# A change to a kernel

A Trainium2 kernel in raw Bass. Each change is traced through the code before it is run; then its result is given, and at the end why.

## The inputs

From the reference program:

~~~python
D_MODEL = 2048
BATCH = 1
SEQ = 256
DEPTH = 1
GRID_W = 64
CTX_LEN = 256
MIX_W = D_MODEL
GDN_W = MIX_W // 2
HYENA_W = MIX_W - GDN_W
GDN_HEADS = 8
GDN_HEAD_DIM = GDN_W // GDN_HEADS
GDN_CONV = 5
GDN_CHUNK = 64
HYENA_CONV = 3
HYENA_EMB = 33
HYENA_FILTER_W = 64
HYENA_DECAY_TARGET = 1e-2
HYENA_FAST_PCT = 0.3
HYENA_SLOW_PCT = 1.5
D_FF = ((8 * D_MODEL // 3 + 255) // 256) * 256
EPS = 1e-6
COL_K = 0
COL_V = COL_K + GDN_W
COL_Q = COL_V + GDN_W
COL_BETA = COL_Q + GDN_W
COL_Z = COL_BETA + 4 * GDN_HEADS
COL_HY = COL_Z + GDN_W
IN_COLS = COL_HY + 3 * HYENA_W
kernel_name = "hybrid_gdn_hyena_prefix_dit_block"
~~~

The reference program's inputs, by name, type and shape:

~~~text
x: float32 [1, 256, 2048]
c: float32 [1, 2048]
ctx: float32 [1, 256, 2048]
c_ctx: float32 [2048]
w_mod: float32 [1, 2048, 12288]
b_mod: float32 [1, 12288]
norm_pre_mix: float32 [1, 2048]
norm_post_mix: float32 [1, 2048]
norm_pre_ffn: float32 [1, 2048]
norm_post_ffn: float32 [1, 2048]
w_in: float32 [1, 2048, 7200]
conv_qkv: float32 [1, 5, 3072]
a_log: float32 [1, 2, 8]
dt_bias: float32 [1, 2, 8]
gdn_norm: float32 [1, 128]
conv_hy: float32 [1, 3, 3072]
conv_hy_b: float32 [1, 3072]
filt_w1: float32 [1, 33, 64]
filt_b1: float32 [1, 64]
filt_freq1: float32 [1, 64]
filt_w2: float32 [1, 64, 64]
filt_b2: float32 [1, 64]
filt_freq2: float32 [1, 64]
filt_w3: float32 [1, 64, 64]
filt_b3: float32 [1, 64]
filt_freq3: float32 [1, 64]
filt_w4: float32 [1, 64, 2048]
hyena_bias: float32 [1, 1024]
w_out: float32 [1, 2048, 2048]
w_gate: float32 [1, 2048, 5632]
w_up: float32 [1, 2048, 5632]
w_down: float32 [1, 5632, 2048]
~~~

## The kernel

This version passes the check below. Parts that the changes do not touch are left out, as marked.

~~~python
from contextlib import ExitStack
import numpy as np
import concourse.bass as bass
from concourse import mybir
F32 = mybir.dt.float32
F32R = mybir.dt.float32r
BF16 = mybir.dt.bfloat16
I32 = mybir.dt.int32
ALU = mybir.AluOpType
ACT = mybir.ActivationFunctionType
P = 128
D = 2048
KT_N = D // P
SEQ = 256
TOK = 512
# ... lines 16 to 31 left out
LEVELS = (1, 2, 4, 8, 16, 32, 64)
RAW_SLOTS, SPLIT_SLOTS = 3, 2
RAW_OF_4 = [0, 1, 2, 1]
class Phase:
    def __init__(self, name, n, iters, raw=None, split=None, joined=False, loads=None):
        self.name, self.n, self.iters, self.joined = name, n, iters, joined
        self.loads = loads or [1] * n
        self.raw = raw or [j % RAW_SLOTS for j in range(n)]
        self.split = split or [j % SPLIT_SLOTS for j in range(n)]
class Stream:
    def __init__(self, phases):
        self.phases, base = {p.name: p for p in phases}, 0
        raw, split = [], []
# ... lines 45 to 51 left out
    def tile(self, p, i, j):
        return p.base + p.n * i + j
# ... lines 54 to 66 left out
    def at(self, t):
        p = next(p for p in reversed(list(self.phases.values())) if t >= p.base)
        return p, (t - p.base) // p.n, (t - p.base) % p.n
# ... lines 70 to 84 left out
        before = sum(1 for t in range(p.base) if self.raw[t] == s)
# ... lines 86 to 90 left out
def host_constants():
# ... lines 92 to 96 left out
    blocks = np.stack([np.where((i // s) % 2 == 0, i >= j, i <= j) for s in LEVELS[1:]])
# ... lines 98 to 103 left out
    C, S = np.cos(t * w), np.sin(t * w)
# ... lines 105 to 118 left out
def build(nc, A, out):
    ctx = ExitStack()
    with ctx:
        base0 = (nc.sbuf_base + 63) // 64 * 64
        KB = 1024
        def at(name, kb, shape, dt=F32):
            return nc.alloc_sbuf_tensor_at(name, shape, dt, offset=base0 + int(kb * KB))
        def sem(name):
            return ctx.enter_context(nc.semaphore(name))
        hh = at("h_hi", 0, [P, KT_N, TOK], F32R)
        hl = at("h_lo", 32, [P, KT_N, TOK], F32R)
# ... lines 130 to 140 left out
        modc = at("mod", 128, [P, 2, 96])
        bmod = at("bmod", 128.75, [P, 96])
# ... lines 143 to 168 left out
        bA, bM, bY, bDT, bD, bBeta = (at(n, G0_ + 1 + 2 * q, [P, NCHUNK, P])
                                      for q, n in enumerate(("A", "M", "YT", "DT", "D", "beta_rows")))
# ... lines 171 to 181 left out
        rqe = at("q_scales", 205.3125, [P, 4])
        ssb = at("sumsq_o", 205.375, [P, 4, 2])
        xc = at("xc", 156, [P, KT_N, TOK])
        xsq = [at(f"x_sq{u}", kb, [P, 4, TOK]) for u, kb in enumerate((188, 148))]
        rr = at("rms", 192, [P, 3, TOK])
# ... lines 187 to 192 stand in the diff
        macc_h = at("w_mod_sum_h", 80, [P, 512])
        mpiece_h = [at(f"w_mod_piece_h{s}", 82 + 2 * s, [P, 512]) for s in range(3)]
        macc_o = at("w_mod_sum_o", 148, [P, 4, 512])
        mtile_o = [at(f"w_mod_tile_o{s}", 188 + 8 * s, [P, TILE]) for s in range(2)]
        macc_d = at("w_mod_sum_d", 22, [P, 512])
        mpiece_d = [at(f"w_mod_piece_d{s}", 24 + 2 * s, [P, 512]) for s in range(4)]
        gb = at("gate_rows", 158.0625, [P, 2, TOK])
# ... lines 200 to 209 left out
        kri = at("k_re_im", 32, [P, KT_N, TOK])[:, :, SEQ:]
# ... lines 211 to 231 left out
        dn = at("down_out", 0, [P, 2, D])
        dsq = at("down_sq", 16, [P, 2, 512])
        r3 = at("rms3", 21, [P, 4, 2])
        dss = at("down_sumsq", 21.0625, [P, 4, 2])
        rdiag = at("rms_diagonal", 20, [P, 2, P])
# ... lines 237 to 243 stand in the diff
        W0, W = Phase("out0", 2, 1), Phase("out", 14, 1)
        Fa0 = Phase("ffa0", 4, 1, [2, 0, 1, 2], [0, 2, 1, 0])
# ... lines 246 to 257 stand in the diff
               "ffa0": in_order("w_ff_t", Fa0, 0), "ffa": in_order("w_ff_t", Fa, 4),
               "ffb": in_order("w_ff_t", Fb, 24)}
        DNK = 11
        kri_d = nc.dram_tensor("k_re_im_spilled", (P, KT_N, SEQ), F32, kind="Internal").ap()
        landed = [sem(f"raw_landed{s}") for s in range(RAW_SLOTS)]
        hi_ready, lo_ready, w_used = sem("w_hi_ready"), sem("w_lo_ready"), sem("w_tile_used")
        head_consts_in = sem("head_consts_in")
        c_in, consts_in, res_in, stored = sem("c_in"), sem("consts_in"), sem("res_in"), sem("stored")
        x_in = [sem(f"x_in{j}") for j in range(4)]
        cs_ready, cs_act, xsq_done, xsum_done, xn_done = sem("c_ready"), sem("c_act"), sem("x_squared"), sem("x_summed"), sem("x_normed")
        xsq_used, xsum_rows = sem("x_sq_used"), sem("x_sum_rows")
        mod_landed = [sem(f"mod_landed{s}") for s in range(len(mraw))]
        lev_in, rates_in, rates_pe, win_ready = sem("lev_in"), sem("window_rates_in"), sem("window_rates_spread"), sem("window_ready")
        mod_used, rows_out, rows_t, mod_cols = sem("mod_tile_used"), sem("mod_rows_out"), sem("mod_rows_t"), sem("mod_cols")
        mpiece_landed, mtile_landed, dpiece_landed = ([sem(f"mod_{n}_landed{s}") for s in range(c)]
                                                      for n, c in (("head", 3), ("out", 2), ("down", 4)))
        first_landed, first_used = [sem(f"mod_first_landed{j}") for j in range(4)], sem("mod_first_used")
# ... lines 275 to 280 stand in the diff
        beta_rows, att_done = sem("beta_rows"), sem("attention_done")
        scan_pe, scan_act, scan_dve = ([sem(f"scan_{n}_{m}") for m in "fb"] for n in ("pe", "act", "dve"))
        o_pe, o_act, o_dve = sem("o_pe"), sem("o_act"), sem("o_dve")
        filt_in, filt_in2, fl_pe, fl_act, fl_dve = (sem("filter_mlp_in"), sem("filter_in"), sem("filter_pe"), sem("filter_act"),
                                                    sem("filter_dve"))
        filt_zero = sem("filter_first_back_tap_zero")
        filt_pad, filt_in_w = sem("filter_rows_padded"), sem("filter_inner_weights_in")
        kri_out, kri_in, dft_in = sem("k_re_im_stored"), sem("k_re_im_back"), sem("dft_back")
        hy_u, hy_p, hy_b, hy_y = sem("hyena_transformed"), sem("hyena_products"), sem("hyena_back"), sem("hyena_out")
        y_hi, y_lo, mix_hi, mix_lo = sem("hyena_hi"), sem("hyena_lo"), sem("mix_hi_ready"), sem("mix_lo_ready")
        wo_free, wo_sq, wo_sum, post1 = sem("out_bank_free"), sem("out_sq"), sem("out_sq_used"), sem("res_done")
        r_ln, r_exp, r_done, h2_s = sem("rms2_log_ready"), sem("rms2_first_ready"), sem("rms2_ready"), sem("h2_scaled")
        s2_sq, s2_sum, h2_f, h2_hi, h2_lo = sem("res_sq"), sem("res_sq_used"), sem("h2_f32"), sem("h2_hi"), sem("h2_lo")
        ff_half, ff_gate = sem("ff_half_out"), sem("ff_gate_summed")
        ff_silu, ff_act, ff_hi, ff_lo = sem("ff_silu"), sem("ff_act"), sem("ff_hi"), sem("ff_lo")
        dn_free, dn_sq, dn_y, dn_r = sem("down_banks_free"), sem("down_sq"), sem("down_last_out"), sem("down_rms_ready")
        dn_t, fin = sem("down_turned"), sem("result_ready")
        LV = range(1, 7)
        STEPS = {"ip": ["tok", "dec", "dT", "kT", "qT", "kk", "u"] + [x for l in LV for x in (f"DN{l}", f"Y{l}", f"UT{l}") if x != "DN1"],
                 "ia": ["lf0", "lf1", "vt", "sq", "e1", "e2", "qn", "kT", "qT", "qe"] + [x for l in LV for x in (f"X{l}", f"Y{l}") if x != "X1"],
                 "iv": ["hv", "nr", "kt", "A", "U0", "D1", "ag"] + [x for l in LV for x in (f"M{l}", f"DT{l}", f"D{l}") if x != "D1"] + ["Z"],
                 "sp": ["z0", "s0", "k1", "z1", "s1", "k2", "z2", "s2", "k3", "z3"],
# ... lines 303 to 318 left out
        def w_sp(e, d, h, name):
            wait_step(e, scan_pe[d], "sp", h, name)
# ... lines 321 to 324 left out
        def w_op(e, h, name):
            wait_step(e, o_pe, "op", h, name)
        def w_ov(e, h, name):
            wait_step(e, o_dve, "ov", h, name)
# ... lines 329 to 335 stand in the diff
        def piece_landed(pairs, u, k):
            s = piece_slot(u, k)
            return 16 * (PAIR_USES[s] * pairs + sum(piece_slot(0, q) == s for q in range(16)) * u
                         + sum(piece_slot(u, q) == s for q in range(k + 1)))
# ... lines 340 to 345 left out
        def bc(a, n=P):
            return a.unsqueeze(2).broadcast_to([a.shape[0], a.shape[1], n])
        def mid(a, m=NCHUNK):
            return a.unsqueeze(1).broadcast_to([a.shape[0], m, a.shape[1]])
        IDN, TRI, ONES = sq[:, 0], (sq[:, 1], sq[:, 2]), sq[:, 3]
        hvv = [t[:].rearrange("p (t c d) -> p t c d", t=7, c=NCHUNK) for t in hv]
        BETA, HALF_BETA, EG, NEG_BETA_EG, E_REM, E_LAST, BETA_GAP = range(7)
        X, Y, Z, F, OO = G[0], G[1], G[2], (G[3], G[4]), G[5]
# ... lines 354 to 374 left out
        def split_hi(e, p, i, j):
            e.wait_ge(landed[p.raw[j]], st.landed(p, i, j))
            e.copy(whi[p.split[j]][:], raw[p.raw[j]][:]).then_inc(hi_ready, 1)
        def split_lo(e, p, i, j):
            e.wait_ge(hi_ready, st.tile(p, i, j) + 1)
            e.tensor_tensor(wlo[p.split[j]][:], raw[p.raw[j]][:], whi[p.split[j]][:].bitcast(F32),
                            ALU.subtract).then_inc(lo_ready, 1)
        def refill(e, split, p, i, j):
            e.wait_ge(w_used, st.tile(p, i, j) + 1)
            for u in st.refill(p, i, j):
                split(e, *u)
        def tile_done(e, p, i, j):
            e.wait_ge(w_used, st.tile(p, i, j) + 1)
        def upper_ready(e, p, i, j):
            e.wait_ge(hi_ready, st.tile(p, i, j) + 1)
        def lower_ready(e, p, i, j):
            e.wait_ge(lo_ready, st.tile(p, i, j) + 1)
        def tile_ready(e, p, i, j):
            upper_ready(e, p, i, j)
            lower_ready(e, p, i, j)
        def mm3(e, o, s, kk, xh, xl, first, last):
            a, b = whi[s][:, kk * P:(kk + 1) * P], wlo[s][:, kk * P:(kk + 1) * P]
            e.matmul(o, a, xh, start=first, stop=False)
            e.matmul(o, a, xl, start=False, stop=False)
            return e.matmul(o, b, xh, start=False, stop=last)
# ... lines 400 to 531 left out
        def uh_pe(pe, h, taps):
            pe.wait_ge(taps_done, taps)
            for t in range(2):
                last = pe.transpose(OO[:, at_chunk(2 + t)], cx1[:, at_chunk(t)], IDN)
# ... lines 536 to 538 left out
        def head_piece(pe, p, i, j, kind, k0, k1):
            n, b = TOK if kind in "kv" else SEQ, O[p.split[j] % 2]
            if k0 == 0:
                wait_count(pe, evac, tile_number(p, i, j) - 1)
            if p is H0 and kind in "kv":
                if k0 == 0:
                    tile_ready(pe, p, i, j)
                for k in range(k0, k1):
                    last = mm3(pe, b[:, :n], p.split[j], k, hh[:, k, :n], hl[:, k, :n], k == 0, k == KT_N - 1)
            else:
                last = mm_term(pe, b[:, :n], p, i, j, lambda k: hh[:, k, :n], lambda k: hl[:, k, :n], 3 * k0, 3 * k1)
            if k1 == KT_N:
                last.then_inc(w_used, 1)
        def filter_mlp_pe(pe, l):
            if l:
                pe.wait_ge(fl_act, l)
# ... lines 555 to 604 left out
        def first_out_piece(pe, j, q):
            s = W0.split[j]
            if q == 0:
                tile_ready(pe, W0, 0, j)
                pe.wait_ge(evac, tile_number(W0, 0, j) - 1)
# ... lines 610 to 616 left out
            if q == 3:
                last.then_inc(w_used, 1)
# ... lines 619 to 657 left out
        def tail_pe(pe):
# ... lines 659 to 678 left out
            uh(); pr(0); scan("z0"); pr(1); scan("s0"); inv("tok"); scan("k1"); pr(2); scan("z1"); inv("dec"); scan("s1")
# ... lines 680 to 684 left out
            scan2("k1"); hu(2); scan2("z1"); pr(25); scan2("s1"); pr(26); hb(0); pr(27); scan2("k2"); pr(28); hu(3); pr(29)
# ... lines 686 to 689 left out
        def _(pe):
            def chunk(m, *between):
                for j in range(4):
                    t = 4 * m + j
                    s = MOD_SLOT[t]
                    pe.wait_ge(mod_landed[s], 16 * MOD_SLOT[:t + 1].count(s))
                    if j == 0 and m >= 2:
                        pe.wait_ge(rows_out, m - 1)
                    if t == 28:
                        pe.wait_ge(fl_act, 11)
                    for kk in range(4):
                        last = pe.matmul(mod_bank(m)[32 * kk:32 * kk + 32, :], cpad[:, 4 * j + kk],
                                         mraw[s][:, kk * 512:(kk + 1) * 512], start=(j == 0), stop=(j == 3))
                    last.then_inc(mod_used, 1)
                    if j == 0 and m:
                        rows_to_columns(m - 1)
                    if j < len(between):
                        between[j]()
            def rows_to_columns(m):
                pe.wait_ge(rows_out, m + 1)
# ... lines 710 to 724 stand in the diff
                    last = pe.matmul(G[0][32 * kk:32 * kk + 32, :], ONES[:, 0:32], xsq[j % 2][:, kk], start=(j == 0), stop=(j == 3))
                last.then_inc(xsq_used, 1)
            def squares_sum():
                pe.wait_ge(xsum_rows, 1)
                pe.matmul(G[2][:, :], ONES, rr[:, 2], start=True, stop=True).then_inc(xsum_done, 1)
# ... lines 730 to 750 left out
            def spectra(n0, n1):
                for n in range(n0, n1):
                    spectrum(n)
            def k_part(k0, k1):
                head_piece(pe, H0, 0, 0, "k", k0, k1)
            def v_part(k0, k1):
                head_piece(pe, H0, 0, 1, "v", k0, k1)
            def q_part(k0, k1):
                head_piece(pe, H0, 0, 2, "q", k0, k1)
# ... lines 760 to 762 left out
            mlp(1)
            pe.wait_ge(cs_ready, 1)
            chunk(0, lambda: (squares(0), squares(1), mlp(2)), lambda: (squares(2), spin(2), taps_(0, 3)),
                  lambda: (squares(3), squares_sum(), taps_(3, 8)))
# ... lines 767 to 781 stand in the diff
            first_chunk(1)
            gates_pe(pe, 3)
            q_part(4, 8)
            first_chunk(2)
# ... lines 786 to 788 left out
            head_pe(pe, Hf, 0, 0, 0, 0)
            for i in range(H.iters):
                head_pe(pe, H, i, 0, 2 * i + 1, 1)
                head_pe(pe, H, i, 6, 2 * i + 2, 0)
            tail_pe(pe)
            def out_tile(j):
                pe.wait_ge(wo_free, j + 3)
                mm_term(pe, O[j % 2][:, :SEQ], W, 0, j, lambda k: mh[:, k], lambda k: ml[:, k], 0, 3 * KT_N).then_inc(w_used, 1)
# ... lines 797 to 800 left out
            def keep_warm(n):
                for _ in range(n):
                    pe.matmul(G[5][:, 0:P], ONES, IDN, start=True, stop=True)
            sum_squares(0, 0, True)
            for j in range(W.n):
# ... lines 806 to 823 left out
            def ff_tiles(p, i, m0, j0=0):
                for j in range(j0, 4):
                    b = (O[0], O[1], G[2], G[3])[j]
                    pe.wait_ge(hi_ready, st.tile(p, i, j) + 1)
# ... lines 828 to 830 left out
                    pe.wait_ge(lo_ready, st.tile(p, i, j) + 1)
                    for k in range(KT_N):
                        last = mm_lower(pe, b, p.split[j], k, h2h[:, k], k == KT_N - 1)
                    last.then_inc(w_used, 1)
            tile_ready(pe, Fa0, 0, 1)
            pe.wait_ge(ff_act, 1)
            for k in range(KT_N):
                pe.wait_ge(h2_lo, k + 1)
                for j in range(2):
                    last = mm_pair(pe, O[j], Fa0.split[j], k, h2[:, k], h2h[:, k], k == 0, k == KT_N - 1)
                    if k == KT_N - 1:
                        last.then_inc(w_used, 1)
# ... lines 843 to 847 left out
            for i in range(DN.iters):
                for j in range(DN.n):
# ... lines 850 to 864 left out
                    last.then_inc(w_used, 1)
# ... lines 866 to 926 left out
        def scan_act_(act, h, u, step):
# ... lines 928 to 934 left out
            for d in BOTH:
# ... lines 936 to 939 left out
                if n >= 2:
                    act.copy(vt[d][:, 1], F[d][:, at_chunk(0)]).then_inc(scan_act[d], 1)
        def uh_act(act, h):
            act.wait_ge(uh_t, h + 1)
            act.copy(utok[:, :, bass.ds(h * P, P)], OO[:, 2 * P:4 * P].rearrange("p (t n) -> p t n", t=2)).then_inc(uh_out, 1)
# ... lines 945 to 947 left out
        def filter_evac(act, q):
            part, f, n = q // 4, (q // 2) % 2, q % 2
            act.wait_ge(fl_pe, 12 + q)
            act.copy(kri_f[part][:, f, 2 * n:2 * n + 2], G[3 + q % 3][:, :].rearrange("p (c n) -> p c n", c=2)).then_inc(fl_act, 1)
        @block.scalar
        def _(act):
            act.dma_start(fw[0:EMB, 0:FW], A["filt_w1"]).then_inc(filt_in, 16)
            act.dma_start(fm[0:EMB, 3], A["c_pos"]).then_inc(filt_in, 16)
            act.dma_start(fv[:], A["filt_v"]).then_inc(filt_in, 16)
            act.dma_start(wrates[:], A["c_rates"]).then_inc(rates_in, 16)
            act.dma_start(fw[0:FW, 3 * FW:3 * FW + 2 * HY_CH], A["filt_w4"]).then_inc(filt_in2, 16)
            act.wait_ge(c_in, 32)
            act.activation(cvec[:, 1], cvec[:, 0], ACT.Tanh, scale=0.5).then_inc(cs_act, 1)
            act.dma_start(hb0[:], A["hyena_bias"]).then_inc(filt_in2, 16)
            act.dma_start(dft_f[:], A["c_dft"][:, 0:2]).then_inc(filt_in2, 16)
# ... lines 963 to 967 left out
            def rows_evac(m):
# ... lines 969 to 971 left out
                act.copy(rows[:], mod_bank(m)[:, :]).then_inc(rows_out, 1)
            def h_part(i):
                act.wait_ge(scal_ready, i + 1)
                for k in range(4 * i, 4 * i + 4):
                    act.activation(xc[:, k, 0:SEQ], xc[:, k, 0:SEQ], ACT.Identity, bias=modc[:, 0, k:k + 1],
                                   scale=scal[:, 0, 0, k:k + 1])
                act.drain()
                for k in range(4 * i, 4 * i + 4):
                    act.wait_ge(hx_ready, k + 1)
                    act.copy(hh[:, k], xc[:, k]).then_inc(h_hi, 1)
            def squares(j):
# ... lines 983 to 985 left out
                act.activation(xsq[j % 2][:], xc[:, 4 * j:4 * j + 4], ACT.Square).then_inc(xsq_done, 1)
# ... lines 987 to 993 left out
            act.wait_ge(xsq_used, 4)
            act.activation(rr[:, 2], G[0][:, :], ACT.Copy, scale=1.0 / 32).then_inc(xsum_rows, 1)
            rows_evac(0)
            rows_evac(1)
# ... lines 998 to 1004 stand in the diff
            filter_evac(act, 4)
            rows_evac(3)
            filter_evac(act, 5)
            act.wait_ge(mod_used, 16)
            split_hi(act, H0, 0, 0)
# ... lines 1010 to 1013 left out
            rows_evac(5)
            act.wait_ge(mod_used, 22)
            split_hi(act, H0, 0, 1)
            h_part(2)
# ... lines 1018 to 1024 stand in the diff
            act.activation(gb[32:48, 0], G[2][32:48, :TOK], ACT.Identity, bias=small[32:48, 1:2])
            act.activation(small[32:48, 4:5], small[32:48, 0:1], ACT.Exp)
            act.drain()
            act.activation(gb[32:48, 1], gb[32:48, 0], ACT.Abs)
# ... lines 1029 to 1032 left out
            def evac_qkv(p, i, j, h, t, middle):
                tile_done(act, p, i, j)
# ... lines 1035 to 1039 left out
                o, s = O[p.split[j] % 2], 1 if t == 2 else 2
                view = o[:, :s * SEQ].rearrange("p (s n) -> p s n", s=s)
                act.copy(pre[:, 0:s, 2:2 + SEQ], view)
                act.activation(silu[t][:], view, ACT.Copy, scale=middle).then_inc(evac, 1)
            def evac_z(p, i, j, h):
                tile_done(act, p, i, j)
                wait_count(act, zs_done, h)
                act.copy(zbuf[:], O[p.split[j]][:, :SEQ]).then_inc(evac, 1)
# ... lines 1048 to 1051 left out
            def evac_hy(p, i, j, taps_before, dst, middle, bias):
                tile_done(act, p, i, j)
                act.wait_ge(taps_done, taps_before)
                o = O[p.split[j]][:, :SEQ]
                act.copy(pre[:, 0, 2:2 + SEQ], o)
# ... lines 1057 to 1067 left out
            def first_act():
                act.wait_ge(w_used, st.tile(H0, 0, 0) + 1)
# ... lines 1070 to 1081 left out
                act.copy(rows[:], G[5][:, :]).then_inc(rows_out, 1)
            def head_act(p, i, j0, g, u):
                def re(t):
                    refill(act, split_hi, p, i, j0 + t)
                def rp():
                    if not (isinstance(g, int) and g == 0):
                        act.wait_ge(w_used, st.tile(p, i, j0))
# ... lines 1089 to 1121 left out
            def tail_act():
# ... lines 1123 to 1150 left out
                def mh_(h0, h1):
                    w_ov(act, h1 - 1, "mix")
                    tile_done(act, HT, 0, HT.n - 1)
                    act.copy(mh[:, h0:h1], mixf[:, h0:h1]).then_inc(mix_hi, 1)
                def yh(c):
                    tile_done(act, HT, 0, HT.n - 1)
                    act.wait_ge(hy_y, c + 1)
                    act.copy(mh[:, 8 + 2 * c:10 + 2 * c], x0[:, 2 * c:2 * c + 2]).then_inc(y_hi, 1)
                act.wait_ge(w_used, st.tile(HT, 0, 0))
# ... lines 1160 to 1182 left out
            def root_guess(summed, sums):
                act.wait_ge(summed, KT_N)
                act.activation(r2[:, 0], sums[:, :SEQ], ACT.Ln, bias=small[:, 9:10], scale=1.0 / D).then_inc(r_ln, 1)
# ... lines 1186 to 1200 left out
            def res_squares(k0, k1):
                act.wait_ge(post1, k1)
                if k1 > 8:
                    act.wait_ge(s2_sum, k1 - 8)
                act.activation(xsq2[:, k0 % 8:(k1 - 1) % 8 + 1], xres[:, k0:k1], ACT.Square).then_inc(s2_sq, 1)
# ... lines 1206 to 1227 left out
            for k in range(KT_N):
                act.wait_ge(h2_f, k + 1)
                act.activation(h2h[:, k], h2f[:, k], ACT.Identity, bias=modc[:, 0, 48 + k:49 + k]).then_inc(h2_hi, 1)
            act.activation(fs[:, 0, 0:1], ONES[:, 0:1], ACT.Silu)
            def ff_act_(p, i, m0):
                for u in range(2):
# ... lines 1234 to 1236 left out
                    act.copy(gs[:, u], gate[:, SEQ:]).then_inc(ff_half, 1)
# ... lines 1238 to 1241 left out
                    act.copy(uh[:, u], up[:, SEQ:]).then_inc(ff_half, 1)
                    refill(act, split_hi, p, i, 2 * u + 1)
                    act.wait_ge(ff_act, m + 3)
                    act.copy(fhi[:, bass.ds(m, 1), :], fa[:, u:u + 1]).then_inc(ff_hi, 1)
# ... lines 1246 to 1264 left out
        mulv, addv, subv = ALU.mult, ALU.add, ALU.subtract
# ... lines 1266 to 1367 left out
        def scan_dve_(v, h, u, step):
# ... lines 1369 to 1377 left out
            if step == "mix":
                w_op(v, h, "tr")
                v.wait_ge(zs_done, h + 1)
                v.scalar_tensor_tensor(out=mixf[:, bass.ds(h, 1), :], in0=F[0][:, 0:SEQ].unsqueeze(1), scalar=small[:, 3:4],
                                       in1=zs[:].unsqueeze(1), op0=mulv, op1=mulv).then_inc(o_dve, 1)
# ... lines 1383 to 1397 left out
            for d in BOTH:
# ... lines 1399 to 1407 left out
                else:
                    w_sp(v, d, h, f"k{n}")
                    last = v.scalar_tensor_tensor(out=vt[d][:, 0], in0=F[d][:, at_chunk(1)],
                                                  scalar=hvv[u][:, NEG_BETA_EG, c, d:d + 1], in1=vt[d][:, 0], op0=mulv, op1=addv)
                last.then_inc(scan_dve[d], 1)
        def filter_mlp_dve(v, l):
            v.wait_ge(fl_pe, l + 1)
            v.tensor_scalar(fm[0:FW, 1], G[3][0:FW, 0:SEQ], fv[:, 2 * l:2 * l + 1], fv[:, 2 * l + 1:2 * l + 2], addv, mulv)
            v.drain()
            v.tensor_scalar(fm[0:FW, 2], fm[0:FW, 1], 1 / (2 * np.pi), 12582912.0, mulv, addv)
            v.drain()
            v.tensor_scalar(fm[0:FW, 2], fm[0:FW, 2], 12582912.0, None, subv)
            for c in TWO_PI:
                v.drain()
                v.scalar_tensor_tensor(out=fm[0:FW, 1], in0=fm[0:FW, 2], scalar=-c, in1=fm[0:FW, 1], op0=mulv, op1=addv)
# ... lines 1423 to 1431 left out
        def filter_sums_dve(v):
            v.drain()
            v.tensor_tensor(filt[0:1, 0, 0:HY_CH], filt[0:1, 0, 0:HY_CH], hb0[:], addv)
            v.wait_ge(filt_zero, 1)
            v.drain()
            for t in range(2):
                v.tensor_tensor(ab[:, 0, t], filt[:, t, 0:HY_CH], filt[:, t, HY_CH:], addv)
# ... lines 1439 to 1441 left out
        def _(v):
# ... lines 1443 to 1445 left out
            v.scalar_tensor_tensor(out=cvec[:, 2], in0=cvec[:, 1], scalar=1.0, in1=cvec[:, 0], op0=addv, op1=mulv)
            v.tensor_tensor(sel[:], IDN[:, 0:2], IDN[:, 32:34], addv)
            v.tensor_tensor(strict[:, 0], TRI[1], IDN, subv)
            v.tensor_tensor(strict[:, 1], TRI[0], IDN, subv)
            v.tensor_copy(trir[:], sq[:, 1:3])
# ... lines 1451 to 1464 stand in the diff
                    last = v.scalar_tensor_tensor(out=scal[:, s_, 0, 4 * i:4 * i + 4], in0=modc[:, s_, 16 + 4 * i:20 + 4 * i],
                                                  scalar=1.0, in1=vec[:, 0, 4 * i:4 * i + 4], op0=addv, op1=mulv)
                last.then_inc(scal_ready, 1)
                v.drain()
                for k in range(4 * i, 4 * i + 4):
                    v.tensor_scalar(xc[:, k, SEQ:TOK], xc[:, k, SEQ:TOK], scal[:, 1, 0, k:k + 1], modc[:, 1, k:k + 1],
                                    mulv, addv).then_inc(hx_ready, 1)
            def h_rest(i):
                for k in range(4 * i, 4 * i + 4):
                    v.wait_ge(h_hi, k + 1)
                    v.tensor_tensor(hl[:, k], xc[:, k], hh[:, k].bitcast(F32), subv).then_inc(h_lo, 1)
# ... lines 1476 to 1483 left out
            v.tensor_scalar(rr[:, 1], G[2][:, :], 1.0 / D, EPS, mulv, addv)
            v.drain()
            newton(v, rr[:, 0], rr[:, 1], rr[:, 2])
            mod_columns(1)
            def x_normed(k0, k1):
                for k in range(k0, k1):
                    last = v.tensor_tensor(xc[:, k], xc[:, k], rr[:, 0], mulv)
                return last
# ... lines 1492 to 1498 stand in the diff
            mod_columns(3)
            h_scales(1)
            split_lo(v, H0, 0, 0)
            h_rest(1)
# ... lines 1503 to 1505 left out
            split_lo(v, H0, 0, 1)
# ... lines 1507 to 1516 left out
            v.tensor_scalar(gb[0:16, 0], gb[0:16, 0], 0.5, 0.5, mulv, addv)
            v.scalar_tensor_tensor(out=gb[32:48, 1], in0=gb[32:48, 0], scalar=0.0, in1=gb[32:48, 1], op0=ALU.max, op1=addv)
# ... lines 1519 to 1534 left out
            def conv_silu(h, t):
                v.wait_ge(tanh_st, 3 * h + (t + 1))
                n = silu[t].shape[1]
                v.scalar_tensor_tensor(out=silu[t][:], in0=th[:, 0:n], scalar=1.0, in1=silu[t][:],
                                       op0=addv, op1=mulv).then_inc(silu_done, 1)
            def z_silu(h):
                v.wait_ge(z_tanh, h + 1)
                v.scalar_tensor_tensor(out=zs[:], in0=zs[:], scalar=1.0, in1=zbuf[:], op0=addv, op1=mulv).then_inc(zs_done, 1)
# ... lines 1543 to 1581 left out
            def head_dve(p, i, j0, g, u):
                def re(t):
                    refill(v, split_lo, p, i, j0 + t)
                def rp():
                    if not (isinstance(g, int) and g == 0):
                        v.wait_ge(w_used, st.tile(p, i, j0))
# ... lines 1588 to 1627 left out
            def tail_dve():
# ... lines 1629 to 1671 left out
                v.wait_ge(w_used, st.tile(HT, 0, 0))
# ... lines 1673 to 1696 left out
            def split_half(s):
                p, i, j = third_ff
                v.wait_ge(hi_ready, st.tile(p, i, j) + 1)
# ... lines 1700 to 1722 left out
            for k in range(KT_N):
                v.scalar_tensor_tensor(out=xres[:, k], in0=ot[:, k], scalar=scal2[:, 0, k:k + 1], in1=xres[:, k],
                                       op0=mulv, op1=addv).then_inc(post1, 1)
# ... lines 1726 to 1728 left out
            def h2_rms(k0, k1):
                v.wait_ge(h2_s, k0 // 4 + 1)
                v.tensor_tensor(h2f[:, k0:k1], h2f[:, k0:k1], mid(r2[:, 0], k1 - k0), mulv).then_inc(h2_f, k1 - k0)
            def h2_rest(k0, k1):
                for k in range(k0, k1):
                    v.wait_ge(h2_hi, k + 1)
                    v.scalar_tensor_tensor(out=h2l[:, k], in0=h2f[:, k], scalar=modc[:, 0, 48 + k:49 + k],
                                           in1=h2h[:, k].bitcast(F32), op0=addv, op1=subv).then_inc(h2_lo, 1)
# ... lines 1737 to 1744 left out
            split_half(1).then_inc(lo_ready, 1)
            h2_rest(10, 16)
            v.drain()
            def ff_dve(p, i, m0, lo, l0):
                for u in range(2):
# ... lines 1750 to 1752 left out
                    v.tensor_tensor(gs[:, u], gate[:, :SEQ], gs[:, u], addv).then_inc(ff_gate, 1)
# ... lines 1754 to 1769 left out
            for i in range(DN.iters):
                for j in range(DN.n):
# ... lines 1772 to 1778 left out
                    if n == 3 and q == DN_TILES - 2:
# ... lines 1780 to 1785 left out
                        v.tensor_scalar(r3[:, 3], r3[:, 0], 1.0 / D, EPS, mulv, addv)
# ... lines 1787 to 1790 left out
            v.scalar_tensor_tensor(out=r3[:, 1], in0=dss[:, 3], scalar=1.0 / D, in1=r3[:, 3], op0=mulv, op1=addv)
            v.drain()
            newton(v, r3[:, 0], r3[:, 1], r3[:, 2])
            for t in range(2):
                v.tensor_scalar(rdiag[:, t], IDN, r3[:, 0, t:t + 1], None, mulv).then_inc(dn_r, 1)
            for m, b in enumerate(TURN_BANKS):
                v.wait_ge(dn_t, m + 1)
                for k in (2 * m, 2 * m + 1):
                    v.scalar_tensor_tensor(out=res[:, k], in0=b[:, (k % 2) * SEQ:(k % 2 + 1) * SEQ], scalar=scal2[:, 2, k:k + 1],
                                           in1=xres[:, k], op0=mulv, op1=addv).then_inc(fin, 1)
        @block.gpsimd
        def _(g):
            def piece(n, k):
                return A["w_mod_t"][4 * n + k // 4][:, k % 4 * 512:(k % 4 + 1) * 512]
# ... lines 1805 to 1811 left out
            g.dma_start(fw[0:FW, FW:2 * FW], A["filt_w2"]).then_inc(filt_in_w, 16)
            g.dma_start(fw[0:FW, 2 * FW:3 * FW], A["filt_w3"]).then_inc(filt_in_w, 16)
            g.dma_start(vec[:], A["norms_t"]).then_inc(consts_in, 16)
            g.dma_start(bmod[:], A["b_mod_t"]).then_inc(consts_in, 16)
# ... lines 1816 to 1818 left out
            g.dma_start(small[32:48, 0:1], A["a_log_t"]).then_inc(head_consts_in, 16)
            g.dma_start(small[32:48, 1:2], A["dt_bias_t"]).then_inc(head_consts_in, 16)
            g.dma_start(taps[:], A["conv_qkv_t"]).then_inc(head_consts_in, 16)
            g.dma_start(hytaps[:], A["conv_hy_t"]).then_inc(head_consts_in, 16)
            g.dma_start(hybias[:], A["conv_hy_b_t"]).then_inc(head_consts_in, 16)
# ... lines 1824 to 1832 stand in the diff
            g.wait_ge(first_used, 4)
            g.wait_ge(w_used, st.tile(H0, 0, 1) + 1)
            head_load(0, 0)
            with g.Fori(0, H.iters) as i:
# ... lines 1837 to 1839 left out
            by_pairs = A["w_mod_t"].rearrange("(c g) p (h f) -> g h p c f", g=4, h=2)
# ... lines 1841 to 1846 left out
            tile_done(g, Fb, Fb.iters - 1, Fb.n - 1)
# ... lines 1848 to 1852 left out
        def _(sp):
            def load(p, i, j):
                n = st.free(st.raw, p, i, j)
                if n is not None:
                    sp.wait_ge(lo_ready, n)
                if p is DN:
                    n, q = DN_GROUP(i, j)
                    rows_ = A["w_down_t"].rearrange("(g n b) p f -> g p n b f", n=4, b=4)[n]
                    to = raw[p.raw[j]][:].rearrange("p (n k f) -> p n k f", n=4, k=4)
                    k0 = 4 * q
                    while k0 < 4 * q + 4:
                        k1 = min(4 * q + 4, k0 // DNK * DNK + DNK)
                        sp.dma_start(to[:, :, k0 - 4 * q:k1 - 4 * q],
                                     rows_[:, :, k0 // DNK, k0 % DNK * P:(k0 % DNK + k1 - k0) * P].rearrange("p n (k f) -> p n k f", f=P))\
                            .then_inc(landed[p.raw[j]], 16)
                        k0 = k1
                    return
                    return
                a, first, step = src[p.name]
                sp.dma_start(raw[p.raw[j]][:], a[step * i + first[j]]).then_inc(landed[p.raw[j]], 16)
            def stream(p):
                if p.iters <= 2:
                    for i in range(p.iters):
                        for j in range(p.n):
                            if p is HT and j == 4:
                                sp.wait_ge(macc_used, HEADS - 1)
                                sp.dma_start(dft[:], A["c_dft"]).then_inc(dft_in, 16)
                                tile_done(sp, H, 2, 7)
                                sp.wait_ge(kri_out, 32)
                                sp.dma_start(kri, kri_d).then_inc(kri_in, 16)
                            if p is W and j == 2:
                                sp.wait_ge(hy_b, 4)
                            if p is Fa0 and j == 2:
                                tile_done(sp, HT, 0, HT.n - 1)
                                sp.wait_ge(hy_p, 8)
                                sp.dma_start(xres[:], A["xres_t"]).then_inc(res_in, 16)
                            load(p, i, j)
                else:
                    with sp.Fori(0, p.iters) as i:
                        for j in range(p.n):
                            load(p, i, j)
            def mod_load(t):
                s = MOD_SLOT[t]
                before = [u for u in range(t) if MOD_SLOT[u] == s]
                if before:
                    sp.wait_ge(mod_used, before[-1] + 1)
                if t == 13:
                    sp.wait_ge(xsq_used, 4)
                elif t == 21:
                    sp.wait_ge(xn_done, 1)
# ... lines 1903 to 1909 stand in the diff
            sp.wait_ge(c_in, 32)
            sp.wait_ge(filt_in, 16 * 3)
            def x_load(j):
                sp.dma_start(xc[:, 4 * j:4 * j + 4], A["xc_t"][:, 4 * j:4 * j + 4]).then_inc(x_in[j], 16)
            x_load(0)
            x_load(1)
            for t in range(32):
                mod_load(t)
# ... lines 1918 to 1926 stand in the diff
                    load(H0, 0, 1)
            sp.wait_ge(mod_used, 31)
            load(H0, 0, 2)
            sp.wait_ge(fl_act, 11)
            for part in range(2):
                sp.dma_start(kri_d[:, 8 * part:8 * part + 8], kri_f[part][:].rearrange("p f c n -> p (f c) n")).then_inc(kri_out, 16)
            for p in (Hf, H, HT, W0):
                stream(p)
            stream(W)
            j = W.n - 1
            sp.wait_ge(landed[W.raw[j]], st.landed(W, 0, j))
            for p in (Fa0, Fa, Fb, DN):
                stream(p)
            for m in range(KT_N):
                sp.wait_ge(fin, m + 1)
                sp.dma_start(out[m], res[:, m]).then_inc(stored, 16)
            sp.wait_ge(stored, 16 * KT_N)
def layouts(inputs):
    f = lambda n: np.ascontiguousarray(inputs[n], dtype=np.float32)
    c = np.ascontiguousarray
    a = {}
    kp = lambda w: w.reshape(w.shape[0] // P, P, w.shape[1])
    cols = lambda vct: c(vct.reshape(-1, P).T)
    def blocks(w):
        k, n = w.shape
        return c(w.reshape(k // P, P, n // P, P).transpose(2, 1, 0, 3).reshape(n // P, P, k))
    wm = f("w_mod")[0]
    a["w_mod_t"] = c(wm.reshape(4, 4, P, 24, 512).transpose(3, 0, 2, 1, 4).reshape(96, P, TILE))
    wi = f("w_in")[0]
    W1 = 1024
    k_, v_, q_ = wi[:, 0:W1], wi[:, W1:2 * W1], wi[:, 2 * W1:3 * W1]
# ... lines 1958 to 1966 stand in the diff
    a["w_ff_t"] = c(np.stack([blocks(f("w_gate")[0]), blocks(f("w_up")[0])], 1).reshape(88, P, TILE))
    wd = f("w_down")[0]
    a["w_down_t"] = c(wd.reshape(4, 11, P, 16, P).transpose(3, 0, 2, 1, 4).reshape(64, P, 11 * P))
    x, ctx_ = f("x")[0], f("ctx")[0]
    xt, ct_ = kp(c(x.T)), kp(c(ctx_.T))
    a["xc_t"] = c(np.concatenate([xt, ct_], -1).transpose(1, 0, 2))
    a["xres_t"] = c(xt.transpose(1, 0, 2))
    a["c_t"] = c(np.stack([cols(f("c")[0]), cols(f("c_ctx"))], -1).reshape(P, 2 * KT_N))
    a["norms_t"] = c(np.stack([cols(f(n)[0]) for n in ("norm_pre_mix", "norm_post_mix", "norm_pre_ffn", "norm_post_ffn")], 1))
    a["b_mod_t"] = cols(f("b_mod")[0])
    cq = f("conv_qkv")[0].reshape(KW, 3, HEADS, P)
    a["conv_qkv_t"] = c(cq.transpose(3, 2, 1, 0).reshape(P, HEADS, 15))
    chy = f("conv_hy")[0].reshape(HW_, 3, HEADS, P)[:, [1, 2, 0]]
    a["conv_hy_t"] = c(chy.transpose(3, 2, 1, 0).reshape(P, HEADS, 9))
    a["conv_hy_b_t"] = c(f("conv_hy_b")[0].reshape(3, HEADS, P)[[1, 2, 0]].transpose(2, 1, 0))
    a["a_log_t"] = c(f("a_log")[0].reshape(16, 1))
    a["dt_bias_t"] = c(f("dt_bias")[0].reshape(16, 1))
    a["gdn_norm_t"] = c(f("gdn_norm")[0].reshape(P, 1))
    for n in ("filt_w1", "filt_w2", "filt_w3", "filt_w4"):
        a[n] = f(n)[0]
    a["filt_v"] = c(np.stack([f(n)[0] for n in ("filt_b1", "filt_freq1", "filt_b2", "filt_freq2", "filt_b3", "filt_freq3")]
# ... lines 1988 to 1991 left out
def kernel(**inputs):
# ... lines 1993 to 2002 left out
    return np.ascontiguousarray(o.transpose(2, 0, 1).reshape(1, SEQ, D))
~~~

## The check

Each version is built for the chip and then run in the instruction-level simulator with its race detector on. The run must end, and the outputs must be finite and agree with the reference within bounds. A version can fail by a data race, a semaphore race, a deadlock, NaN or inf, wrong values, a read of memory that it has not written, or a refusal by the build. The simulator fills memory that was never written with NaN and refuses most reads of bytes that still belong to an earlier tile.

## Change 1, to the kernel above

~~~diff
--- before.py
+++ after.py
@@ -187,6 +187,8 @@
         rows = at("mod_rows", 198, [P, TOK])
         cpad = at("c_padded", 201.0625, [P, KT_N, 32])
         sel = at("row_select", 203.0625, [P, 2])
+        gw = at("w_gates", 120, [P, KT_N, 32])
+        gsel = at("gate_select", 200, [P, 2, 2, 16])
         mraw = [at(f"w_mod_raw{s}", kb, [P, TILE]) for s, kb in enumerate((88, 104, 96, 112, 64, 72, 140, 188, 24, 148))]
         mraw_h = [at(f"w_mod_raw_h{j}", kb, [P, TILE]) for j, kb in enumerate((164, 172, 180, 148))]
         MOD_SLOT = [0, 1, 2, 3, 4, 5, 6, 0, 1, 2, 3, 4, 5, 9, 6, 0, 4, 5, 6, 4, 5, 7, 8, 6, 4, 8, 6, 4, 8, 5, 4, 6]
@@ -237,7 +239,6 @@
         res = at("result", 48, [P, KT_N, SEQ])
         G = [ctx.enter_context(nc.psum_tensor(f"g{i}", [P, 512], F32)) for i in range(6)]
         O = [ctx.enter_context(nc.psum_tensor(f"o{i}", [P, 512], F32)) for i in range(2)]
-        GA = Phase("gates", 1, 1, [2], [1])
         H0, Hf = Phase("head0", 3, 1, [2, 1, 0], [0, 3, 0]), Phase("heads_first", 6, 1, [1, 0] * 3, [1, 0] * 3)
         H = Phase("heads", 12, 3, [1, 0] * 6, [1, 0] * 6, joined=True)
         HT = Phase("heads_tail", 11, 1, [1, 0] * 5 + [1], [1, 0] * 5 + [1])
@@ -246,12 +247,12 @@
         Fa, Fb = Phase("ffa", 4, 5, RAW_OF_4, [1, 0] * 2), Phase("ffb", 4, 16, RAW_OF_4, [1, 0] * 2)
         DN_TILES = FF_T // 4
         DN = Phase("down", 44, 1, split=[1, 0] * 22, loads=[2 if q in (2, 5, 8) else 1 for q in range(DN_TILES)] * 4)
-        st = Stream([GA, H0, Hf, H, HT, W0, W, Fa0, Fa, Fb, DN])
+        st = Stream([H0, Hf, H, HT, W0, W, Fa0, Fa, Fb, DN])
         st.plan()
         N_CONST, N_HEAD_CONST = 2, 6
         in_order = lambda a, p, first: (A[a], [first + j for j in range(p.n)], p.n)
         of_heads = lambda h: [7 * (h + 1) + j for j in range(3)] + [7 * h + j for j in range(3, 6)]
-        src = {"gates": in_order("w_gates_t", GA, 0), "head0": in_order("w_heads_t", H0, 0),
+        src = {"head0": in_order("w_heads_t", H0, 0),
                "heads_first": (A["w_heads_t"], of_heads(0), 0), "heads": (A["w_heads_t"], of_heads(1) + of_heads(2), 14),
                "heads_tail": (A["w_heads_t"], [7 * HEADS - 4, 7 * HEADS - 3, 7 * HEADS - 2] + [7 * h + 6 for h in range(HEADS)], 0),
                "out0": in_order("w_out_t", W0, 0), "out": in_order("w_out_t", W, 2),
@@ -275,6 +276,7 @@
         mtile_done, macc_used = sem("mod_late_piece_done"), sem("mod_sum_used")
         scal_ready, hx_ready, h_hi, h_lo = sem("scales_ready"), sem("h_ctx_scaled"), sem("h_hi_ready"), sem("h_lo_ready")
         gates_act, gates_dve, gates_t = sem("gates_act"), sem("gates_dve"), sem("gates_pe")
+        gw_in, gparts, gparts_out, gsum = sem("gate_weights_in"), sem("gate_parts"), sem("gate_parts_out"), sem("gates_summed")
         evac, taps_done, tanh_st, silu_done = sem("head_tile_out"), sem("conv_taps_done"), sem("conv_tanh"), sem("silu_done")
         z_tanh, zs_done, uh_t, uh_out = sem("z_tanh"), sem("z_silu_done"), sem("uh_transposed"), sem("uh_out")
         inv_pe, inv_act, inv_dve = sem("inverse_pe"), sem("inverse_act"), sem("inverse_dve")
@@ -329,7 +331,7 @@
         HEAD_TILES, TAIL_TILES = "kvqzxh", "zxh" + "y" * HEADS
         FIRST_OUT = (0, 1, 2, 3, 4, 5, 6, 8, 9, 10, 11, 12, 13, 14, 15, 7)
         def tile_number(p, i, j):
-            return st.tile(p, i, j) - 1
+            return st.tile(p, i, j)
         PAIR_USES, HEAD_PIECES = (11, 11, 10), 16 * (HEADS - 1)
         def piece_slot(u, k):
             return (k + u) % 3
@@ -710,15 +712,18 @@
                 if m:
                     pe.wait_ge(mod_cols, m)
                 for b in range(4):
-                    last = pe.matmul(G[1][:, b * 2:(b + 1) * 2], rows[:, b * P:(b + 1) * P], sel[:], start=True, stop=True)
+                    last = pe.transpose(G[1][:, b * P:(b + 1) * P], rows[:, b * P:(b + 1) * P], IDN)
                 last.then_inc(rows_t, 1)
-            def gates_part(k0, k1):
-                if k0 == 0:
-                    tile_ready(pe, GA, 0, 0)
-                for k in range(k0, k1):
-                    pe.wait_ge(h_lo, k + 1)
-                    last = mm3(pe, G[2][:, :TOK], GA.split[0], k, hh[:, k, :], hl[:, k, :], k == 0, k == KT_N - 1)
-                return last
+            def gates_part(i):
+                if i == 0:
+                    pe.wait_ge(gw_in, 16)
+                pe.wait_ge(h_hi, 4 * i + 4)
+                for g in range(4):
+                    last = pe.matmul(G[2][32 * g:32 * g + 32, :], gw[:, 4 * i + g], xc[:, 4 * i + g], start=(i == 0), stop=(i == 3))
+                last.then_inc(gparts, 1)
+            def gates_sum():
+                pe.wait_ge(gparts_out, 1)
+                pe.matmul(G[2][0:64, :], gsel[:].rearrange("p a q r -> p (a q r)"), rr[:, 2], start=True, stop=True).then_inc(gsum, 1)
             def squares(j):
                 pe.wait_ge(xsq_done, j + 1)
                 for kk in range(4):
@@ -767,15 +772,16 @@
             chunk(1)
             chunk(2, lambda: spectra(0, 2), lambda: spectra(2, 3), lambda: spectra(3, 5), lambda: spectra(5, 7))
             chunk(3, lambda: spectra(7, 8), lambda: spectra(8, 10), lambda: spectra(10, 11), lambda: spectra(11, 13))
-            chunk(4, lambda: spectra(13, 15), lambda: spectra(15, 16), lambda: gates_part(0, 2), lambda: gates_part(2, 4))
-            chunk(5, lambda: k_part(0, 2), lambda: k_part(2, 4), lambda: gates_part(4, 6), lambda: gates_part(6, 8))
-            chunk(6, lambda: k_part(4, 6), lambda: k_part(6, 8), lambda: gates_part(8, 10), lambda: gates_part(10, 12))
-            chunk(7, lambda: k_part(8, 10), lambda: k_part(10, 12), lambda: v_part(0, 2))
+            chunk(4, lambda: spectra(13, 15), lambda: spectra(15, 16), lambda: gates_part(0))
+            chunk(5, lambda: k_part(0, 2), lambda: k_part(2, 4), lambda: gates_part(1))
+            chunk(6, lambda: k_part(4, 6), lambda: k_part(6, 8), lambda: v_part(0, 2), lambda: gates_part(2))
+            chunk(7, lambda: k_part(8, 10), lambda: k_part(10, 12), lambda: v_part(2, 4))
             rows_to_columns(7)
-            v_part(2, 8)
-            gates_part(12, KT_N).then_inc(w_used, 1)
+            v_part(4, 12)
+            gates_part(3)
             k_part(12, KT_N)
-            v_part(8, KT_N)
+            gates_sum()
+            v_part(12, KT_N)
             first_chunk(0)
             gates_pe(pe, 1)
             q_part(0, 4)
@@ -998,7 +1004,6 @@
             filter_evac(act, 0)
             filter_evac(act, 1)
             rows_evac(2)
-            split_hi(act, GA, 0, 0)
             filter_evac(act, 2)
             h_part(0)
             filter_evac(act, 3)
@@ -1018,7 +1023,9 @@
             rows_evac(6)
             rows_evac(7)
             h_part(3)
-            tile_done(act, GA, 0, 0)
+            act.wait_ge(gparts, 4)
+            act.copy(rr[:, 2], G[2][:, :]).then_inc(gparts_out, 1)
+            act.wait_ge(gsum, 1)
             act.wait_ge(gates_dve, 1)
             act.wait_ge(head_consts_in, 16 * N_HEAD_CONST)
             act.activation(gb[0:16, 0], G[2][0:16, :TOK], ACT.Tanh, scale=0.5)
@@ -1451,14 +1458,19 @@
             v.drain()
             v.tensor_scalar(cvec[:, 2], cvec[:, 2], 0.5, None, mulv)
             v.tensor_tensor(sel[:], sel[:], IDN[:, 64:66], addv)
+            v.memset(gsel[:], 0.0)
             v.drain()
+            v.tensor_reduce(gsel[:, :, 0], IDN.rearrange("p (g a r) -> p a r g", g=4, a=2), mybir.AxisListType.X, addv)
             v.tensor_tensor(sel[:], sel[:], IDN[:, 96:98], addv)
             v.tensor_copy(cpad[:, :, 0:2], cvec[:, 2].rearrange("p (k q) -> p k q", q=2)).then_inc(cs_ready, 1)
             def mod_columns(m):
                 c0 = 4 * (m // 2) + 16 * (m % 2)
                 v.wait_ge(rows_t, m + 1)
-                v.tensor_tensor(modc[:, :, c0:c0 + 4], G[1][:, 0:8].rearrange("p (b q) -> p q b", q=2),
-                                bmod[:, c0:c0 + 4].unsqueeze(1).broadcast_to([P, 2, 4]), addv).then_inc(mod_cols, 1)
+                v.tensor_reduce(modc[:, :, c0:c0 + 4], G[1][:, :].rearrange("p (b g r) -> p r b g", b=4, g=4)[:, 0:2],
+                                mybir.AxisListType.X, addv).then_inc(mod_cols, 1)
+                v.drain()
+                v.tensor_tensor(modc[:, :, c0:c0 + 4], modc[:, :, c0:c0 + 4],
+                                bmod[:, c0:c0 + 4].unsqueeze(1).broadcast_to([P, 2, 4]), addv)
             def h_scales(i):
                 v.drain()
                 for s_ in range(2):
@@ -1492,7 +1504,6 @@
             x_normed(0, 4)
             h_scales(0)
             x_normed(4, 8)
-            split_lo(v, GA, 0, 0)
             mod_columns(2)
             h_rest(0)
             x_normed(8, KT_N).then_inc(xn_done, 1)
@@ -1824,9 +1835,10 @@
             g.dma_start(small[:, 2:3], A["gdn_norm_t"]).then_inc(head_consts_in, 16)
             g.wait_ge(mod_used, 32)
             for j in range(4):
-                if j < 2:
-                    g.wait_ge(h_lo, (8, KT_N)[j])
-                elif j == 3:
+                if j < 3:
+                    g.wait_ge(h_lo, (8, 12, KT_N)[j])
+                    g.wait_ge(gparts, (2, 3, 4)[j])
+                else:
                     g.wait_ge(kri_out, 32)
                 g.dma_start(mraw_h[j][:], A["w_mod_t"][48 + j]).then_inc(first_landed[j], 16)
             g.dma_start(lev[:].bitcast(F32), A["c_lev"]).then_inc(lev_in, 16)
@@ -1903,7 +1915,7 @@
                 elif t == 22:
                     sp.wait_ge(fl_act, 11)
                 elif t == 29:
-                    sp.wait_ge(lo_ready, 3)
+                    sp.wait_ge(lo_ready, 2)
                 sp.dma_start(mraw[s][:], A["w_mod_t"][4 * (t // 8) + 16 * (t // 4 % 2) + t % 4]).then_inc(mod_landed[s], 16)
             sp.dma_start(cvec[:, 0], A["c_t"]).then_inc(c_in, 16)
             sp.dma_start(sqt[:], A["c_sq"]).then_inc(c_in, 16)
@@ -1918,9 +1930,9 @@
                 if t < 2:
                     x_load(t + 2)
                 if t == 10:
+                    sp.dma_start(gw[:].rearrange("p k n -> p (k n)"), A["w_gates_t"]).then_inc(gw_in, 16)
+                elif t == 17:
                     sp.wait_ge(fl_dve, 11)
-                    load(GA, 0, 0)
-                elif t == 17:
                     load(H0, 0, 0)
                 elif t == 23:
                     sp.wait_ge(mod_used, 21)
@@ -1958,9 +1970,7 @@
     ba = wi[:, 3 * W1:3 * W1 + 32]
     z_ = wi[:, 3 * W1 + 32:4 * W1 + 32]
     hy = wi[:, 4 * W1 + 32:]
-    gates = np.zeros((D, P), np.float32)
-    gates[:, 0:16], gates[:, 32:48] = ba[:, 0:16], ba[:, 16:32]
-    a["w_gates_t"] = blocks(gates)
+    a["w_gates_t"] = c(ba.reshape(KT_N, P, 32).transpose(1, 0, 2).reshape(P, KT_N * 32))
     parts = [blocks(w) for w in (k_, v_, q_, z_, hy[:, W1:2 * W1], hy[:, 2 * W1:], hy[:, 0:W1])]
     a["w_heads_t"] = c(np.stack(parts, 1).reshape(56, P, TILE))
     a["w_out_t"] = blocks(f("w_out")[0])
~~~

### Trace

**Step 1. The hunks in order.**
- Buffers: `gw` [P,16,32] at 120 KB (2 KiB) and `gsel` [P,2,2,16] at 200 KB (256 B).
- Phase `GA` leaves the stream, so every tile number drops by one. `src` loses "gates".
- New semaphores: `gw_in`, `gparts`, `gparts_out`, `gsum`.
- `tile_number` loses its `- 1`.
- `rows_to_columns`: four 128-wide transposes into all of `G[1]`, replacing four 2-column matmuls.
- `gates_part(i)`: plain matmuls from `gw` and `xc` into four quadrants of `G[2]`, waiting on `h_hi`. `gates_sum` folds them.
- PE schedule: gates pieces thinned out, and `v_part(0, 2)` moved into chunk 6.
- ACT: the GA split goes; `G[2]` is copied to `rr[:, 2]`, then `gsum` is awaited.
- DVE: `gsel` is built, `mod_columns` becomes reduce plus add, and the GA split goes.
- GpSimd: `mraw_h` loads wait on `h_lo` 8, 12, 16 and `gparts` 2, 3, 4.
- SP: `lo_ready` 3 becomes 2, `gw` is loaded at t == 10, and the `fl_dve` wait moves to t == 17.
- Host: `w_gates_t` is [P, 512].

**Step 2. New buffers.** `gsel` occupies 200 to 200.25 KB. `rows` (512 fp32, 2 KiB) ends at 200 and `cpad` starts at 201.0625, so it meets neither. `gw` occupies 120 to 122 KB. The mod slot at 112 ends at 120, and `modc` starts at 128. The filter buffers and the raw and split slots are in unprinted lines, so whether anything else uses 120 KB cannot be settled.

**Step 3. Counts without GA.** H0 tiles are now 0, 1, 2. The v tile waits `lo_ready` 2, and SP at t == 29 waits `lo_ready` 2, which is the split of H0 tile 1; formerly 3. `tile_number(H0, 0, 0)` is 0 as before (1 − 1). The counts agree.

**Step 4. `gsel` and the fold.** `v.memset(gsel[:], 0.0)`, then a drain, then the reduce into `gsel[:, :, 0]`. Partition 32g + 16a + r is summed over g, so row (a, r) gets a one there. As a stationary of 64 columns, index 32a + 16q + r, it puts gates 0–15 on partitions 0–15 and 16–31 on 32–47, which is what ACT reads. `cs_ready`, incremented later on the DVE, is waited for by PE before chunk 0. The values are right.

**Step 5. The `G[2]` partial sums.** Each g writes one 32-partition quadrant, with start at i = 0 and stop at i = 3. The Trainium skill's PSUM page gives `first_mm` a zero region of bank × written quadrants, so the four groups do not clear one another. ACT waits `gparts` 4, copies, and increments `gparts_out`; PE waits for it before rewriting `G[2]`; ACT waits `gsum`. That chain closes.

**Step 6. `xc` as the moving operand.** `gates_part(i)` waits `h_hi` 4i + 4. ACT copies `hh[:, k]` only after `hx_ready` k + 1 and after its own in-place scaling and drain, so both halves of `xc[:, k]` are final. The overwriting loads at 164, 172 and 180 KB (k = 4–7, 8–11, 12–15) wait `gparts` 2, 3, 4 and `h_lo` 8, 12, 16. The `xc` side is ordered.

**Step 7. Transposes and `mod_columns`.** Row 32g + r is summed over g for r = 0, 1 by the view `[:, 0:2]`, giving [P, 2, 4], the shape of the `modc` slice. `mod_cols` fires on the reduce, the only reader of `G[1]`. The in-place add follows a drain, and `h_scales` drains before reading. No fault here.

**Step 8. Waits that left with the old `gates_part`.** It held `pe.wait_ge(h_lo, k + 1)` for each k. The new one holds only `h_hi`. Who else makes PE wait for `hl`? `head_piece` for H0 k and v calls `tile_ready` at k0 == 0, then `mm3(..., hh[:, k, :n], hl[:, k, :n], ...)`, with no `h_lo` wait. The writer is DVE `h_rest(i)`: wait `h_hi` k + 1, subtract into `hl[:, k]`, increment `h_lo`.

**Step 9. k = 0 to 3.** `k_part(0, 2)` waits `lo_ready` 1. DVE issues `h_rest(0)` before `split_lo(v, H0, 0, 0)`, and the DVE queue is strict FIFO, each op starting after the earlier one drains. These reads are covered by another wait.

**Step 10. k = 4 to 7.** `k_part(4, 6)` follows `rows_to_columns(5)` in chunk 6, which waits `mod_cols` 5, that is `mod_columns(4)`. `h_rest(1)` comes after `mod_columns(3)`; three unprinted lines follow it. If `mod_columns(4)` is there, these reads are covered incidentally.

**Step 11. k = 8 to 11.** Chunk 7 runs t = 28, then `rows_to_columns(6)` (`rows_out` 7, `mod_cols` 6), then `k_part(8, 10)`. `mod_columns(5)` supplies the scale columns 24–27 that `h_scales(2)` needs, `h_scales(2)` gates `h_part(2)`, and only then does `h_hi` 9 let `h_rest(2)` run. So `mod_cols` 6 precedes `h_rest(2)` and proves nothing about it. ACT's path to `rows_evac(6)` shows no `h_lo` wait in the printed lines. The read of `hl[:, 8]` appears unordered.

**Step 12. k = 12 to 15.** Printed order: `rows_to_columns(7)`, `v_part(4, 12)`, `gates_part(3)`, `k_part(12, KT_N)`. The latest PE waits are `mod_cols` 7, which comes before `h_scales(3)`, and `h_hi` 16. `h_rest(3)` starts each subtraction from that same `h_hi`: for k = 15 it waits `h_hi` 16, the very value that releases PE. PE then issues four gate matmuls and reads `hl[:, 12]` through `hl[:, 15]`. The next PE wait, `gparts_out`, comes after `k_part`, and it leads to ACT, not DVE. Nothing orders DVE's write of `hl[:, 15]` with PE's read. The old `gates_part(12, KT_N)` waited `h_lo` 16 exactly here.

**Step 13. Remaining places.** `v_part(0, 2)` now runs in chunk 6 on `O[1]`; `mod_bank` is unprinted, so a clash with chunk 6's bank cannot be excluded. GpSimd still waits `h_lo` 16, but that does not hold PE back before `k_part`.

**Step 14. Weighing.** The lost `h_lo` wait leaves SBUF reads of `hl` unordered with DVE writes on every schedule, certainly for k = 12–15 and by the printed lines for k = 8–11. Stale or unwritten `hl` would be a consequence when the timing is bad. The forecast is that the race detector reports PE's read of `h_lo` against the DVE subtraction.

Verdict before the run: it fails with a data race (chance of passing: 5 in 100).

### Result

The version failed with a data race.

~~~text
RaceCondition: Single-core race (core 0)
READ(h_lo_50) without proper synchronization with prior op WRITE(h_lo_50) which is DVE instruction #115, but this READ is only synchronized with DVE instructions through #114.
Prior Instruction I-10070 : DVE TensorTensor wait:S[h_hi_ready]>=9 out=[dt.float32r@h_lo_50_set+4096:[[8192, 128], [1, 512]]] in=[dt.float32@xc_131_set+4096:[[8192, 128], [1, 512]], dt.float32@h_hi_49_set+4096:[[8192, 128], [1, 512]]] op=AluOpType.subtract  update:S[h_lo_ready]++1
Current Instruction I-530 :  PE Matmult out=[dt.float32@o0_set:[[512, 128], [1, 512]]] in=[dt.float32r@h_lo_50_set+4096:[[8192, 128], [1, 512]], dt.float32r@w_hi0_54_set+1024:[[2048, 128], [1, 128]]] start_tensor_calc=False stop_tensor_calc=False tile_size=(128, 128) tile_position=(0, 0) 
~~~

## Trying a fix

Step 11 found this. Offset 4096 / 512 is k = 8: DVE instruction #115 writes `hl[:, 8]` after `h_hi_ready` 9, and I-530 reads it into `o0`, `k_part(8, 10)`. PE needs `h_lo` k + 1. Inside `head_piece` the wait covers every k and v piece, including step 12's.

~~~diff
--- before.py
+++ after.py
@@ -547,4 +547,5 @@
                     tile_ready(pe, p, i, j)
                 for k in range(k0, k1):
+                    pe.wait_ge(h_lo, k + 1)
                     last = mm3(pe, b[:, :n], p.split[j], k, hh[:, k, :n], hl[:, k, :n], k == 0, k == KT_N - 1)
             else:
~~~

Each read of `hl[:, k]` now follows its subtraction, and `q_part` comes after the wait for `h_lo` 16. Deadlock is unlikely: the old gates pieces made PE wait for `h_lo` 4, 8 and 12 in chunks 4, 5 and 6, no later than the new waits, and for 16 after `rows_to_columns(7)`. The remaining risks are `v_part(0, 2)` against the unprinted `mod_bank(6)`, and the space of `gw` at 120 KB. They weigh little against a pass. Chance of passing: 88 in 100.

The patched version passed the check.

The pass confirms the fault: PE lacked the order on `hl`. It does not show that the patch holds on silicon, since the patched version was not run on a chip. The patch cures the fault. In PE's order each v slice follows the same k slice, so the v waits add no order. Only PE's possible lead over DVE's subtraction is given up. One wait for `h_lo` k1 per k piece would also serve, more coarsely.

## Why change 1 failed

The deciding rule is that engines order only through semaphores: the Trainium skill's overview page states it. Before the change, `gates_part(8, 10)` and `gates_part(10, 12)` in chunk 6 executed `pe.wait_ge(h_lo, k + 1)` up to 12, so a neighbour covered `k_part(8, 10)`. The new `gates_part(2)` waits `h_hi` 12, on which `h_rest(2)` itself waits. A chip could read stale `hl` too; no run shows it.

The trace in hindsight. Step 11 decided it, though it overlooked that `gates_part(2)` had just waited `h_hi` 12. Step 12 found the same gap for k = 12 to 15, which the failing run did not reach.

False: step 8, "The new one holds only `h_hi`": it also waits `gw_in` 16 at i = 0. Step 9, "each op starting after the earlier one drains": a Vector op that is not held starts earlier; its conclusion for k = 0 to 3 stands through `lo_ready`.

Step 10 rested on left-out lines. The open doubts of steps 2 and 13, over 120 KB and `mod_bank`, are settled for the simulator by the patched version's pass.

To carry over. When a change drops a semaphore wait, check every later access on the same engine that relied on it; a wait on the producer's input (`h_hi`) does not cover its output (`h_lo`).
